# A change to a kernel

A Trainium2 kernel in raw Bass. Each change is traced through the code before it is run; then its result is given, and at the end why.

## The inputs

From the reference program:

~~~python
D_MODEL = 1024
BATCH = 1
SEQ = 256
DEPTH = 1
LRU_HEADS = 8
LRU_WIDTH = D_MODEL // 2
LRU_HEAD_DIM = LRU_WIDTH // LRU_HEADS
LRU_CONV = 4
LRU_C = 8.0
ATTN_HEADS = 8
ATTN_WIDTH = D_MODEL // 2
HEAD_DIM = ATTN_WIDTH // ATTN_HEADS
MIX_WIDTH = LRU_WIDTH + ATTN_WIDTH
IN_WIDTH = 2 * LRU_WIDTH + 3 * ATTN_WIDTH
MOBA_BLOCK = 256
MOBA_TOPK = 3
Q_CHUNK = 32
D_FF = 2816
FFN_CONV = 3
EPS = 1e-6
kernel_name = 'hybrid_rglru_moba_convffn'
_drawn_inputs = setup_inputs
def setup_inputs(seed: int = 0) -> dict:
    key = jax.random.key(seed)
    ks = jax.random.split(key, 24)
    f32 = jnp.float32
    def nrm(k, shape, scale):
        return jax.random.normal(k, shape, f32) * scale
    def gain(k, n):
        return 1.0 + 0.05 * jax.random.normal(k, (DEPTH, n), f32)
    u = jax.random.uniform(ks[11], (DEPTH, LRU_WIDTH), f32, 0.9, 0.999)
    a_base = u ** (1.0 / LRU_C)
    return {
        'x': nrm(ks[0], (BATCH, SEQ, D_MODEL), 1.0),
        'mix_norm_g': gain(ks[1], D_MODEL),
        'w_in': nrm(ks[2], (DEPTH, D_MODEL, IN_WIDTH), D_MODEL ** -0.5),
        'lru_conv_w': nrm(ks[3], (DEPTH, LRU_CONV, LRU_WIDTH), LRU_CONV ** -0.5),
        'lru_conv_b': nrm(ks[4], (DEPTH, LRU_WIDTH), 0.02),
        'lru_w_a': nrm(ks[5], (DEPTH, LRU_HEADS, LRU_HEAD_DIM, LRU_HEAD_DIM), LRU_HEAD_DIM ** -0.5),
        'lru_b_a': nrm(ks[6], (DEPTH, LRU_WIDTH), 0.02),
        'lru_w_i': nrm(ks[7], (DEPTH, LRU_HEADS, LRU_HEAD_DIM, LRU_HEAD_DIM), LRU_HEAD_DIM ** -0.5),
        'lru_b_i': nrm(ks[8], (DEPTH, LRU_WIDTH), 0.02),
        'lru_lambda': jnp.log(a_base) - jnp.log1p(-a_base),
        'q_norm_g': gain(ks[9], HEAD_DIM),
        'k_norm_g': gain(ks[10], HEAD_DIM),
        'lru_out_g': gain(ks[12], LRU_WIDTH),
        'attn_out_g': gain(ks[13], ATTN_WIDTH),
        'w_out': nrm(ks[14], (DEPTH, MIX_WIDTH, D_MODEL), MIX_WIDTH ** -0.5),
        'ffn_norm_g': gain(ks[15], D_MODEL),
        'w_up': nrm(ks[16], (DEPTH, D_MODEL, 2 * D_FF), D_MODEL ** -0.5),
        'ffn_conv_w': nrm(ks[17], (DEPTH, FFN_CONV, 2 * D_FF), FFN_CONV ** -0.5),
        'ffn_conv_b': nrm(ks[18], (DEPTH, 2 * D_FF), 0.02),
        'w_down': nrm(ks[19], (DEPTH, D_FF, D_MODEL), D_FF ** -0.5),
    }
def setup_inputs(seed=0):
    import zlib
    import numpy as np
    out = dict(_drawn_inputs(seed))
    spreads = {}
    factors = {'lru_b_a': 21.553, 'lru_b_i': 8.0, 'ffn_conv_b': 4.836}
    for name, (base, spread) in spreads.items():
        noise = np.random.default_rng([zlib.crc32(name.encode()), seed]).standard_normal(out[name].shape)
        drawn = base * np.exp(spread * noise) if base else spread * noise
        out[name] = jnp.asarray(drawn.astype(out[name].dtype))
    for name, factor in factors.items():
        out[name] = (out[name] * factor).astype(out[name].dtype)
    return out
~~~

## The kernel

This version passes the check below. Parts that the changes do not touch are left out, as marked.

~~~python
from contextlib import ExitStack
import concourse.bass as bass
from concourse import mybir
F32 = mybir.dt.float32
F32R = mybir.dt.float32r
ACT = mybir.ActivationFunctionType
ALU = mybir.AluOpType
AX_X = mybir.AxisListType.X
P = 128
D_MODEL = 1024
SEQ = 256
LRU_WIDTH = 512
LRU_HEADS = 8
LRU_HEAD_DIM = LRU_WIDTH // LRU_HEADS
LRU_CONV = 4
LRU_C = 8.0
ATTN_WIDTH = 512
HEADS = 8
HEAD_DIM = ATTN_WIDTH // HEADS
# ... lines 20 to 22 left out
KC = D_MODEL // P
TT = SEQ // P
LC = LRU_WIDTH // P
STEPS = D_FF // P
# ... lines 27 to 37 stand in the diff
LOOP_UNITS = 3 * LOOP_STEPS
U_LOOP = U_FFN + 5
U_LAST = U_LOOP + LOOPS * LOOP_UNITS
UNITS = U_LAST + 1
DMAS = UNITS // 2
assert (STEPS - 2) % LOOP_STEPS == 0 and LOOP_UNITS % RING == 0 and LOOP_UNITS == 2 * RAW and UNITS % 2 == 0
MIX_G, CONV_W, CONV_B, B_A, B_I, LAMBDA = 0, 8, 24, 28, 32, 36
LRU_G, ATTN_G, FFN_G, Q_G, K_G = 40, 44, 48, 56, 57
FFN_W, FFN_B = 58, 58 + FFN_CONV * 2 * STEPS
N_PAR = FFN_B + 2 * STEPS
def build_layer(nc, x, stream, params, gates, out):
    with ExitStack() as ctx:
        def sb(name, shape, dt=F32):
            return ctx.enter_context(nc.sbuf_tensor(name, shape, dt))
        def sem(name):
            return ctx.enter_context(nc.semaphore(name))
        bank = [ctx.enter_context(nc.psum_tensor(f"bank{b}", [P, 512], F32)) for b in range(8)]
        raw = [sb(f"raw{r}", [P, 2 * UNIT]) for r in range(RAW)]
        w_hi = [sb(f"w_hi{r}", [P, UNIT], F32R) for r in range(RING)]
        w_lo = [sb(f"w_lo{r}", [P, UNIT], F32R) for r in range(RING)]
        x_tok = sb("x_tok", [P, TT, D_MODEL])
        h_hi = sb("h_hi", [P, KC, SEQ], F32R)
        h_lo = sb("h_lo", [P, KC, SEQ], F32R)
        mix_hi = sb("mix_hi", [P, KC, SEQ], F32R)
        mix_lo = sb("mix_lo", [P, KC, SEQ], F32R)
        xc = sb("xc", [P, LC, SEQ])
        gate_r = sb("gate_r", [P, LC, SEQ])
        gate_i = sb("gate_i", [P, LC, SEQ])
        decay = sb("decay", [P, LC, SEQ])
        tanh_a = sb("tanh_a", [P, LC, SEQ])
        ygate = sb("ygate", [P, LC, SEQ])
        qk_tok = sb("qk_tok", [P, 2 * TT, ATTN_WIDTH])
        q_T = sb("q_T", [P, LC, SEQ])
        k_T = sb("k_T", [P, LC, SEQ])
        v_tok = sb("v_tok", [P, TT, ATTN_WIDTH])
        p_T = sb("p_T", [P, HEADS, SCORES])
        act_hi = sb("act_hi", [P, 2, SEQ], F32R)
        act_lo = sb("act_lo", [P, 2, SEQ], F32R)
        neg_dist = sb("neg_dist", [P, SCORES])
        ident = sb("ident", [P, P])
        ones = sb("ones", [P, P])
        diag = sb("diag", [P, TT, P])
# ... lines 80 to 86 stand in the diff
        prod = [gate_i[:, j, :] for j in range(2)]
        y_attn = [q_T[:, :, :].rearrange("p c t -> p (c t)")[:, 0:512],
                  q_T[:, :, :].rearrange("p c t -> p (c t)")[:, 512:1024]]
        w_gate = p_T[:, 4:8, :].rearrange("p h s -> p (h s)")[:, 0:2 * LC * P].rearrange(
# ... lines 91 to 94 left out
        sq_tok = flat(p_T)[:, 2560:3072]
        eps = small[:, 0:1]
        x_ss, x_rms, x_rstd = small[:, 2:4], small[:, 4:6], small[:, 6:8]
        lam_u, lam_z, lam_z2, lam_s, log_c = (small[:, 8 + 4 * j:12 + 4 * j] for j in range(5))
        row_sum = small[:, 28:44].rearrange("p (h m) -> p h m", m=TT)
        neg_max = small[:, 44:60].rearrange("p (h m) -> p h m", m=TT)
        row_rec = small[:, 60:76].rearrange("p (h m) -> p h m", m=TT)
        q_scale = small[:, 76:80]
        y_rms, y_rstd = small[:, 80:82], small[:, 82:84]
# ... lines 104 to 107 left out
        qk_ss, qk_rms, qk_rstd = (small[:, 104 + 32 * j:136 + 32 * j].rearrange("p (g h) -> p g h", h=HEADS)
                                  for j in range(3))
        raw_landed = [sem(f"raw_landed{r}") for r in range(RAW)]
        x_landed = [sem(f"x_landed{m}") for m in range(TT)]
        par_landed, first_landed = sem("par_landed"), sem("first_landed")
        gates_landed = sem("gates_landed")
        out_stored = sem("out_stored")
        hi_done, lo_done, unit_used = sem("hi_done"), sem("lo_done"), sem("unit_used")
        consts = sem("consts")
# ... lines 117 to 123 stand in the diff
        gates_done, gates_read = sem("gates_done"), sem("gates_read")
        lam_exp, log_c_done = sem("lam_exp"), sem("log_c_done")
        decay_done, a2_done, one_m_a2, root_done = sem("decay_done"), sem("a2_done"), sem("one_m_a2"), sem("root_done")
# ... lines 127 to 133 stand in the diff
        scores, shifted, probs_done = sem("scores"), sem("shifted"), sem("probs_done")
        pT, pT_read = sem("pT"), sem("pT_read")
        o_done, attn_out, a_sq, a_rms_done, a_normed = (
            sem("o_done"), sem("attn_out"), sem("a_sq"), sem("a_rms_done"), sem("a_normed"))
        aT, aT_hi = sem("aT"), sem("aT_hi")
        wout_done, x2_done, f_sq, f_rms_done, f_rec, f_normed = (
            sem("wout_done"), sem("x2_done"), sem("f_sq"), sem("f_rms_done"), sem("f_rec"), sem("f_normed"))
        fT, fT_hi, fT_lo = sem("fT"), sem("fT_hi"), sem("fT_lo")
        up_base, conv_g_done, conv_v_done, gelu_done, act_ready = (
            sem("up_base"), sem("conv_g_done"), sem("conv_v_done"), sem("gelu_done"), sem("act_ready"))
        tap_g, tap_v, prod_done, act_hi_done = sem("tap_g"), sem("tap_v"), sem("prod_done"), sem("act_hi_done")
        chain = sem("chain")
        pool_chain = sem("pool_chain")
        down_done, final = sem("down_done"), sem("final")
        def raw_unit(u):
            return raw[(u // 2) % RAW][:, UNIT * (u % 2):UNIT * (u % 2 + 1)]
        def by_chunk(tile):
            return tile[:, :].rearrange("p (kc n) -> p kc n", kc=KC)
        def ffn_units(s):
            if s == 0:
# ... lines 154 to 165 stand in the diff
            return value if it is None else it * per + value
        block = ctx.enter_context(nc.Block())
        @block.sync
        def _(sp):
            x_t = x[0].rearrange("(m p) d -> m p d", p=P)
            for m in range(TT):
                sp.dma_start(x_tok[:, m, :], x_t[m]).then_inc(x_landed[m], 16)
            sp.dma_start(raw[0][:, 0:UNIT], stream[0, :, 0:UNIT]).then_inc(first_landed, 16)
            sp.dma_start(raw[0][:, UNIT:2 * UNIT], stream[0, :, UNIT:2 * UNIT]).then_inc(raw_landed[0], 16)
# ... lines 175 to 219 left out
        def _(act):
# ... lines 221 to 228 left out
            def his(*units):
                for u in units:
                    hi(u)
# ... lines 232 to 235 left out
            for m in range(TT):
# ... lines 237 to 240 left out
                act.activation(x_rms[:, m:m + 1], x_ss[:, m:m + 1], ACT.Sqrt, bias=eps,
                               scale=1.0 / D_MODEL).then_inc(x_rms_done, 1)
            act.wait_ge(x_rec, 1)
            act.activation(x_norm[0], x_tok[:, 0, :], ACT.Copy, scale=x_rstd[:, 0:1]).then_inc(x_normed, 1)
            his(0)
            act.wait_ge(par_landed, 16)
            for kc in range(KC):
# ... lines 248 to 364 stand in the diff
                    act.wait_ge(x2_done, 2 * m + n + 1)
                    if m or n:
                        act.wait_ge(f_sq, 2 * m + n)
                    act.activation(sq_tok, x_tok[:, m, 512 * n:512 * (n + 1)], ACT.Square,
                                   accum_out=f_ss[:, 2 * m + n:2 * m + n + 1]).then_inc(f_sq, 1)
                act.wait_ge(f_added, m + 1)
                act.activation(f_rms[:, m:m + 1], f_sum[:, m:m + 1], ACT.Sqrt, bias=eps,
                               scale=1.0 / D_MODEL).then_inc(f_rms_done, 1)
                act.wait_ge(f_rec, m + 1)
                act.activation(x_norm[m][:, 0:512], x_tok[:, m, 0:512], ACT.Copy,
                               scale=f_rstd[:, m:m + 1]).then_inc(f_normed, 1)
# ... lines 376 to 407 left out
        def _(dve):
            links = [0]
            def link(ins):
                links[0] += 1
# ... lines 412 to 418 stand in the diff
                for u in units:
                    lo(u)
            def make_diag(rms, rstd, m, done):
                link(dve.reciprocal(rstd[:, m:m + 1], rms[:, m:m + 1]))
                dve.tensor_scalar(diag[:, m, :], ident[:, :], rstd[:, m:m + 1], None, ALU.mult).then_inc(done, 1)
# ... lines 424 to 426 left out
            for m in range(TT):
                dve.wait_ge(x_rms_done, m + 1)
                dve.reciprocal(x_rstd[:, m:m + 1], x_rms[:, m:m + 1]).then_inc(x_rec, 1)
            dve.wait_ge(x_rec, TT)
            dve.tensor_scalar(x_norm[1], x_tok[:, 1, :], x_rstd[:, 1:2], None, ALU.mult).then_inc(x_normed, 1)
            los(0)
            for kc in range(KC):
# ... lines 434 to 443 stand in the diff
            link(dve.tensor_tensor(lam_z, lam_u, lam_z2, ALU.mult))
            link(dve.tensor_tensor(lam_z2, lam_z, lam_z, ALU.mult))
            link(dve.tensor_scalar(lam_s, lam_z2, 1.0 / 17, None, ALU.mult))
            for k in range(7, 0, -1):
                link(dve.scalar_tensor_tensor(lam_s, lam_s, 1.0 / (2 * k + 1), lam_z2, ALU.add, ALU.mult))
            link(dve.scalar_tensor_tensor(lam_s, lam_s, 1.0, lam_z, ALU.add, ALU.mult))
# ... lines 450 to 563 stand in the diff
                    half = slice(512 * n, 512 * (n + 1))
                    if m == TT - 1 and n == 1:
# ... lines 566 to 572 stand in the diff
                                  ALU.add).then_inc(f_added, 1)
                dve.wait_ge(f_rms_done, m + 1)
                dve.reciprocal(f_rstd[:, m:m + 1], f_rms[:, m:m + 1]).then_inc(f_rec, 1)
                dve.wait_ge(f_rec, m + 1)
                dve.tensor_scalar(x_norm[m][:, 512:1024], x_tok[:, m, 512:1024], f_rstd[:, m:m + 1], None,
                                  ALU.mult).then_inc(f_normed, 1)
            for kc in range(KC):
                if kc % 2 == 0:
                    dve.wait_ge(fT_hi, kc + 2)
# ... lines 582 to 619 left out
            ffn_taps(STEPS - 1, 1, tap_v, conv_v_done)
            ffn_act(STEPS - 1)
            for m in range(TT):
# ... lines 623 to 629 stand in the diff
            def three(acc, lhs_hi, lhs_lo, rhs_hi, rhs_lo, first, last):
                pe.matmul(acc, lhs_hi, rhs_hi, start=first, stop=False)
                pe.matmul(acc, lhs_hi, rhs_lo, start=False, stop=False)
                return pe.matmul(acc, lhs_lo, rhs_hi, start=False, stop=last)
            def split(u, it=None):
                pe.wait_ge(lo_done, at_pass(it, LOOP_UNITS, u + 1))
            def cols_unit(u, acc, h_ready=None, it=None):
                split(u, it)
                whi, wlo = by_chunk(w_hi[u % RING]), by_chunk(w_lo[u % RING])
                for kc in range(KC):
                    if h_ready is not None:
                        pe.wait_ge(h_ready, kc + 1)
# ... lines 642 to 651 stand in the diff
                                    w_hi[u % RING][:, cols], w_lo[u % RING][:, cols], kc == 0, kc == KC - 1)
                ins.then_inc(unit_used, 1)
            def down_like(u, banks, m, lhs_hi, lhs_lo, first, last):
                tok = slice(P * m, P * (m + 1))
                return [three(banks[2 * m + n][:, :], lhs_hi[:, tok], lhs_lo[:, tok],
                              w_hi[u % RING][:, 512 * n:512 * (n + 1)], w_lo[u % RING][:, 512 * n:512 * (n + 1)],
                              first, last) for n in range(2)]
            pe.wait_ge(consts, 2)
            pe.wait_ge(x_normed, TT)
            for kc in range(KC):
# ... lines 662 to 688 stand in the diff
                if h == 0:
                    pe.wait_ge(qkT_read, LC)
# ... lines 691 to 742 stand in the diff
                for m in range(TT):
                    ins = out_unit(u, m)[-1]
# ... lines 745 to 763 stand in the diff
                pe.wait_ge(f_normed, 2 * m + 2)
                for kc in range(KC):
                    ins = pe.transpose(f_at(kc)[:, P * m:P * (m + 1)], x_norm[m][:, P * kc:P * (kc + 1)], ident[:, :])
                    if m == TT - 1 and kc % 2 == 1:
                        ins.then_inc(fT, 1)
            for m in range(TT):
# ... lines 770 to 777 stand in the diff
                    if m == 0 and j == KC - 1:
                        second.then_inc(wout_done, 1)
                    elif m == 1:
                        second.then_inc(unit_used, 1)
# ... lines 782 to 784 left out
            def ffn_up(s, it=None):
                for which, u in enumerate(ffn_units(s)[0:2]):
                    if s >= 2:
                        pe.wait_ge((conv_g_done, conv_v_done)[which], at_pass(it, LOOP_STEPS, s - 1))
                    cols_unit(u, up_bank(s, which)[:, 0:SEQ], fT_lo if s == 0 and which == 0 else None, it)
            def ffn_down(s, u, it=None):
# ... lines 791 to 797 stand in the diff
                            end.then_inc(down_done, 1)
                if s < STEPS - 1:
                    ends[-1].then_inc(unit_used, 1)
# ... lines 801 to 809 left out
def lay_out(v, np):
    def by_channels(w, col, width, n):
        part = w[:, col:col + width].reshape(KC, P, n, P)
        return part.transpose(2, 1, 0, 3).reshape(n, P, UNIT)
# ... lines 814 to 816 left out
    w_in, w_up = v["w_in"][0], v["w_up"][0]
    gate_units = by_channels(w_up, 0, D_FF, STEPS)
    value_units = by_channels(w_up, D_FF, D_FF, STEPS)
    down_units = by_rows(v["w_down"][0], STEPS)
    ffn = [gate_units[0], value_units[0]]
    for s in range(1, STEPS):
# ... lines 823 to 831 stand in the diff
        np.stack(ffn)])
    stream = units.reshape(DMAS, 2, P, UNIT).transpose(0, 2, 1, 3).reshape(DMAS, P, 2 * UNIT)
    rows = [v["mix_norm_g"], v["lru_conv_w"], v["lru_conv_b"], v["lru_b_a"], v["lru_b_i"], v["lru_lambda"],
# ... lines 835 to 838 left out
    for g, w in enumerate((v["lru_w_a"][0], v["lru_w_i"][0])):
        for h in range(LRU_HEADS):
            at = LRU_HEAD_DIM * (h % 2)
# ... lines 842 to 859 left out
~~~

## The check

Each version is built for the chip and then run in the instruction-level simulator with its race detector on. The run must end, and the outputs must be finite and agree with the reference within bounds. A version can fail by a data race, a semaphore race, a deadlock, NaN or inf, wrong values, a read of memory that it has not written, or a refusal by the build. The simulator fills memory that was never written with NaN and refuses most reads of bytes that still belong to an earlier tile.

## Change 1, to the kernel above

~~~diff
--- before.py
+++ after.py
@@ -27,11 +27,13 @@
 UNIT = 1024
 RAW = 6
 RING = 6
+P_SLOTS = 5
 MASKED = -3.0e38
 KEYS = [P, 2 * P]
 KEY_AT = [0, P]
 SCORES = sum(KEYS)
-U_X, U_Q, U_K, U_Y, U_V, U_O = 0, 4, 8, 12, 16, 20
+U_Q, U_K, U_X, U_Y, U_V, U_O = 0, 4, 8, 12, 16, 20
+VECTOR_HI = range(18, 23)
 U_FFN = 28
 LOOP_STEPS = 4
 LOOPS = (STEPS - 2) // LOOP_STEPS
@@ -80,7 +82,7 @@
         par = sb("par", [P, N_PAR])
         small = sb("small", [P, 200])
         probs = [qk_tok[:, :, :].rearrange("p a b -> p (a b)")[:, SCORES * j:SCORES * (j + 1)]
-                 for j in range(4)]
+                 for j in range(P_SLOTS)]
         conv_g = [xc[:, j, :] for j in range(2)]
         conv_v = [xc[:, 2 + j, :] for j in range(2)]
         gelu_g = [gate_r[:, j, :] for j in range(2)]
@@ -117,7 +119,7 @@
         dist_done = sem("dist_done")
         warm, x_normed = sem("warm"), sem("x_normed")
         x_sq, x_sq_1 = sem("x_sq"), sem("x_sq_1")
-        q_scale_done, f_added = sem("q_scale_done"), sem("f_added")
+        own_hi, q_scale_done, f_added = sem("own_hi"), sem("q_scale_done"), sem("f_added")
         x_rms_done, x_rec = sem("x_rms_done"), sem("x_rec")
         xT, hT_hi, hT_lo = sem("xT"), sem("hT_hi"), sem("hT_lo")
         conv_base, conv_done = sem("conv_base"), sem("conv_done")
@@ -127,7 +129,7 @@
         lru_in, scan_done = sem("lru_in"), sem("scan_done")
         ygate_done, y_done, y_sq = sem("ygate_done"), sem("y_done"), sem("y_sq")
         y_sum, y_rms_done, y_diag, y_bc = sem("y_sum"), sem("y_rms_done"), sem("y_diag"), sem("y_bc")
-        y_scaled, mix_ready = sem("y_scaled"), sem("mix_ready")
+        mix_ready = sem("mix_ready")
         qk_sq, qk_sum, qk_rms_done, qk_norm = sem("qk_sq"), sem("qk_sum"), sem("qk_rms_done"), sem("qk_norm")
         qkT, qkT_read = sem("qkT"), sem("qkT_read")
         v_ready = sem("v_ready")
@@ -154,12 +156,18 @@
                 return [U_FFN, U_FFN + 1]
             return [U_FFN + 3 * s - 1 + k for k in range(3)]
         def up_bank(s, which):
-            return bank[(0, 1, 4, 5)[2 * (s % 2) + which]]
-        DOWN = (2, 3, 6, 7)
-        O_ACC = (0, 1, 4, 5)
-        QK_T = (2, 3, 4, 5)
+            return bank[(0, 1, 6, 7)[2 * (s % 2) + which]]
+        Q_ACC, K_ACC, X_ACC = bank[0:2], bank[2:4], bank[4:8]
+        Y_ACC, V_ACC = bank[2:4], bank[4:6]
+        QK_T = bank[0:4]
+        S_BANK, P_BANK = bank[0:2], bank[6:8]
+        Y_NORM, O_BANK, A_T = bank[3], bank[2:4], bank[4:6]
+        O_ACC = (bank[0], bank[1], bank[6], bank[7])
+        DOWN = (bank[4], bank[5], bank[2], bank[3])
+        def hi_count(u):
+            return u + 1 - sum(v <= u for v in VECTOR_HI)
         def f_at(kc):
-            return bank[DOWN[kc // 2]][:, SEQ * (kc % 2):SEQ * (kc % 2 + 1)]
+            return DOWN[kc // 2][:, SEQ * (kc % 2):SEQ * (kc % 2 + 1)]
         def slope(h):
             return 2.0 ** (-8.0 * (h + 1) / HEADS)
         def at_pass(it, per, value):
@@ -248,117 +256,112 @@
                 act.wait_ge(xT, kc + 1)
                 act.activation(h_hi[:, kc, :], bank[kc][:, 0:SEQ], ACT.Copy,
                                scale=par[:, MIX_G + kc:MIX_G + kc + 1]).then_inc(hT_hi, 1)
+                if kc == 3:
+                    his(1)
+            his(2, 3, 4, 5, 6, 7, 8)
+            def squares(g, acc, last_unit):
+                act.wait_ge(unit_used, last_unit + 1)
+                if g >= 1:
+                    act.wait_ge(qk_sum, g)
+                act.activation(sq_tok, acc[:, :], ACT.Square).then_inc(qk_sq, 1)
+            def roots(g):
+                act.wait_ge(qk_sum, g + TT)
+                act.activation(qk_rms[:, g:g + TT, :], qk_ss[:, g:g + TT, :], ACT.Sqrt, bias=eps,
+                               scale=1.0 / HEAD_DIM).then_inc(qk_rms_done, 1)
+            def conv_first(c):
+                act.wait_ge(unit_used, U_X + c + 1)
+                w3 = CONV_W + (LRU_CONV - 1) * LC + c
+                act.activation(xc[:, c, :], X_ACC[c][:, 0:SEQ], ACT.Identity, bias=par[:, CONV_B + c:CONV_B + c + 1],
+                               scale=par[:, w3:w3 + 1]).then_inc(conv_base, 1)
+            def exps(h):
+                act.wait_ge(shifted, h + 1)
+                for m in range(TT):
+                    part = slice(KEY_AT[m], KEY_AT[m] + KEYS[m])
+                    act.activation(probs[h % P_SLOTS][:, part], probs[h % P_SLOTS][:, part], ACT.Exp, scale=-1.0,
+                                   bias=neg_max[:, h, m:m + 1],
+                                   accum_out=row_sum[:, h, m:m + 1]).then_inc(probs_done, 1)
+            def p_out(h):
+                act.wait_ge(pT, h + 1)
+                act.activation(p_T[:, h, :], P_BANK[h % 2][:, 0:SCORES], ACT.Copy).then_inc(pT_read, 1)
+            squares(0, Q_ACC[0], U_K - 1)
+            squares(1, Q_ACC[1], U_K - 1)
+            roots(0)
+            his(9, 10, 11, 12)
+            squares(2, K_ACC[0], U_X - 1)
+            squares(3, K_ACC[1], U_X - 1)
+            roots(2)
+            his(13, 14)
+            conv_first(0)
+            his(15)
+            conv_first(1)
+            act.wait_ge(q_scale_done, 1)
+            for c in range(LC):
+                act.wait_ge(qkT, c + 1)
+                act.activation(q_T[:, c, :], QK_T[c][:, 0:SEQ], ACT.Copy, scale=q_scale[:, c:c + 1])
+                act.activation(k_T[:, c, :], QK_T[c][:, SEQ:2 * SEQ], ACT.Copy,
+                               scale=par[:, K_G:K_G + 1]).then_inc(qkT_read, 1)
+            his(16)
             act.activation(lam_z, par[:, LAMBDA:LAMBDA + LC], ACT.Abs).then_inc(lam_exp, 1)
-            his(1)
+            conv_first(2)
             act.wait_ge(lam_exp, 1)
             act.activation(lam_u, lam_z, ACT.Exp, scale=-1.0).then_inc(lam_exp, 1)
-            his(2, 3)
-            for c in range(LC):
-                act.wait_ge(unit_used, U_X + c + 1)
-                w3 = CONV_W + (LRU_CONV - 1) * LC + c
-                act.activation(xc[:, c, :], bank[c][:, 0:SEQ], ACT.Identity, bias=par[:, CONV_B + c:CONV_B + c + 1],
-                               scale=par[:, w3:w3 + 1]).then_inc(conv_base, 1)
-                his(U_Q + c)
-            his(8)
-            def squares(m, u, b):
-                act.wait_ge(unit_used, u)
-                if m >= 1:
-                    act.wait_ge(qk_sum, m)
-                act.activation(sq_tok, bank[b][:, :], ACT.Square).then_inc(qk_sq, 1)
-            squares(0, U_K, 4)
-            his(9)
-            squares(1, U_K, 5)
+            exps(0)
+            exps(1)
+            his(17)
+            conv_first(3)
+            exps(2)
+            exps(3)
             for c in range(LC):
                 act.wait_ge(gates_done, c + 1)
-                act.activation(gate_r[:, c, :], bank[c][:, 0:SEQ], ACT.Sigmoid,
+                act.activation(gate_r[:, c, :], X_ACC[c][:, 0:SEQ], ACT.Sigmoid,
                                bias=par[:, B_A + c:B_A + c + 1])
-                act.activation(gate_i[:, c, :], bank[c][:, SEQ:2 * SEQ], ACT.Sigmoid,
+                act.activation(gate_i[:, c, :], X_ACC[c][:, SEQ:2 * SEQ], ACT.Sigmoid,
                                bias=par[:, B_I + c:B_I + c + 1]).then_inc(gates_read, 1)
-                if c == 1:
-                    his(10)
-            his(11)
+            exps(4)
             act.wait_ge(log_c_done, 1)
             act.wait_ge(gates_read, LC)
             for c in range(LC):
                 act.activation(decay[:, c, :], gate_r[:, c, :], ACT.Exp, scale=log_c[:, c:c + 1])
                 act.activation(tanh_a[:, c, :], gate_r[:, c, :], ACT.Tanh,
                                scale=log_c[:, c:c + 1]).then_inc(decay_done, 1)
-            his(12)
             act.wait_ge(decay_done, LC)
             act.activation(flat(gate_r), flat(decay), ACT.Square).then_inc(a2_done, 1)
-            squares(2, U_Y, 6)
-            his(13)
-            squares(3, U_Y, 7)
-            act.wait_ge(qk_sum, 4)
-            act.activation(qk_rms, qk_ss, ACT.Sqrt, bias=eps, scale=1.0 / HEAD_DIM).then_inc(qk_rms_done, 1)
+            p_out(0)
+            p_out(1)
+            exps(5)
+            exps(6)
+            exps(7)
             act.wait_ge(one_m_a2, 1)
             act.activation(flat(tanh_a), flat(tanh_a), ACT.Sqrt, scale=-1.0).then_inc(root_done, 1)
-            his(14, 15)
-            act.wait_ge(q_scale_done, 1)
-            for c in range(LC):
-                act.wait_ge(qkT, c + 1)
-                act.activation(q_T[:, c, :], bank[QK_T[c]][:, 0:SEQ], ACT.Copy, scale=q_scale[:, c:c + 1])
-                act.activation(k_T[:, c, :], bank[QK_T[c]][:, SEQ:2 * SEQ], ACT.Copy,
-                               scale=par[:, K_G:K_G + 1]).then_inc(qkT_read, 1)
-                if c == 1:
-                    his(16)
-            his(17)
+            p_out(2)
+            p_out(3)
             for j in range(2):
                 act.wait_ge(unit_used, U_Y + 2 * j + 2)
-                act.activation(ygate[:, 2 * j:2 * j + 2, :], bank[j][:, :].rearrange("p (c t) -> p c t", c=2),
+                act.activation(ygate[:, 2 * j:2 * j + 2, :], Y_ACC[j][:, :].rearrange("p (c t) -> p c t", c=2),
                                ACT.Gelu_apprx_tanh).then_inc(ygate_done, 1)
-            def exps(h):
-                act.wait_ge(shifted, h + 1)
-                for m in range(TT):
-                    part = slice(KEY_AT[m], KEY_AT[m] + KEYS[m])
-                    act.activation(probs[h % 4][:, part], probs[h % 4][:, part], ACT.Exp, scale=-1.0,
-                                   bias=neg_max[:, h, m:m + 1],
-                                   accum_out=row_sum[:, h, m:m + 1]).then_inc(probs_done, 1)
-            def p_out(h):
-                act.wait_ge(pT, h + 1)
-                act.activation(p_T[:, h, :], bank[2 + h % 2][:, 0:SCORES], ACT.Copy).then_inc(pT_read, 1)
-            exps(0)
-            exps(1)
-            his(18)
+            for h in range(4, HEADS):
+                p_out(h)
             act.wait_ge(y_done, 1)
             act.activation(flat(xc), flat(ygate), ACT.Square).then_inc(y_sq, 1)
-            his(19)
-            p_out(0)
-            p_out(1)
-            exps(2)
-            exps(3)
-            his(20)
-            p_out(2)
-            p_out(3)
-            exps(4)
-            exps(5)
-            his(21)
-            p_out(4)
-            p_out(5)
-            his(22)
-            exps(6)
-            exps(7)
+            his(23, 24)
             act.wait_ge(y_sum, 1)
-            act.activation(y_rms, bank[2][:, 0:TT], ACT.Sqrt, bias=eps, scale=1.0 / LRU_WIDTH).then_inc(y_rms_done, 1)
-            his(23)
-            p_out(6)
-            p_out(7)
+            act.activation(y_rms, Y_NORM[:, 0:TT], ACT.Sqrt, bias=eps, scale=1.0 / LRU_WIDTH).then_inc(y_rms_done, 1)
+            his(25)
             for m in range(TT):
                 act.wait_ge(unit_used, U_O)
-                act.activation(v_tok[:, m, :], bank[6 + m][:, :], ACT.Copy).then_inc(v_ready, 1)
-            his(24)
+                act.activation(v_tok[:, m, :], V_ACC[m][:, :], ACT.Copy).then_inc(v_ready, 1)
+            his(26)
             for m in range(TT):
                 act.wait_ge(attn_out, m + 1)
                 act.activation(sq_tok, y_attn[m], ACT.Square, accum_out=a_ss[:, m:m + 1]).then_inc(a_sq, 1)
                 act.wait_ge(a_sq, m + 1)
                 act.activation(a_rms[:, m:m + 1], a_ss[:, m:m + 1], ACT.Sqrt, bias=eps,
                                scale=1.0 / ATTN_WIDTH).then_inc(a_rms_done, 1)
-            his(25)
+            his(27)
             for c in range(LC):
                 act.wait_ge(aT, c // 2 + 1)
-                act.activation(mix_hi[:, LC + c, :], bank[2 + c // 2][:, SEQ * (c % 2):SEQ * (c % 2 + 1)], ACT.Copy,
+                act.activation(mix_hi[:, LC + c, :], A_T[c // 2][:, SEQ * (c % 2):SEQ * (c % 2 + 1)], ACT.Copy,
                                scale=par[:, ATTN_G + c:ATTN_G + c + 1]).then_inc(aT_hi, 1)
-            his(26, 27)
             for m in range(TT):
                 hi(U_FFN + m)
                 for n in range(2):
@@ -412,7 +415,13 @@
                 ins.then_inc(chain, 1)
                 dve.wait_ge(chain, links[0])
             def lo(u, it=None):
-                dve.wait_ge(hi_done, at_pass(it, LOOP_UNITS, u + 1))
+                if u in VECTOR_HI:
+                    dve.wait_ge(raw_landed[(u // 2) % RAW], 16 * (u // 2 // RAW + 1))
+                    dve.wait_ge(unit_used, u - RING + 1)
+                    dve.tensor_copy(w_hi[u % RING][:, :], raw_unit(u)).then_inc(own_hi, 1)
+                    dve.wait_ge(own_hi, u - VECTOR_HI[0] + 1)
+                else:
+                    dve.wait_ge(hi_done, at_pass(it, LOOP_UNITS, hi_count(u)))
                 dve.tensor_tensor(w_lo[u % RING][:, :], raw_unit(u), w_hi[u % RING][:, :].bitcast(F32),
                                   ALU.subtract).then_inc(lo_done, 1)
             def los(*units):
@@ -434,10 +443,65 @@
                 dve.wait_ge(hT_hi, kc + 1)
                 dve.scalar_tensor_tensor(h_lo[:, kc, :], bank[kc][:, 0:SEQ], par[:, MIX_G + kc:MIX_G + kc + 1],
                                          h_hi[:, kc, :].bitcast(F32), ALU.mult, ALU.subtract).then_inc(hT_lo, 1)
-            los(1)
+                if kc == 3:
+                    los(1)
+            los(2, 3)
             dve.wait_ge(dist_done, TT + HEADS)
             dve.tensor_scalar(q_scale, q_scale, par[:, Q_G:Q_G + 1], None, ALU.mult).then_inc(q_scale_done, 1)
-            los(2)
+            los(4, 5, 6, 7, 8)
+            def head_sums(g):
+                dve.wait_ge(qk_sq, g + 1)
+                dve.tensor_reduce(qk_ss[:, g, :], sq_tok.rearrange("p (h d) -> p h d", h=HEADS), AX_X,
+                                  ALU.add).then_inc(qk_sum, 1)
+            def head_norms(g, acc):
+                dve.wait_ge(qk_rms_done, g // TT + 1)
+                link(dve.reciprocal(qk_rstd[:, g:g + TT, :], qk_rms[:, g:g + TT, :]))
+                for m in range(TT):
+                    dve.tensor_tensor(qk_tok[:, g + m, :].rearrange("p (h d) -> p h d", h=HEADS),
+                                      acc[m][:, :].rearrange("p (h d) -> p h d", h=HEADS),
+                                      qk_rstd[:, g + m, :].unsqueeze(2).to_broadcast([P, HEADS, HEAD_DIM]),
+                                      ALU.mult).then_inc(qk_norm, 1)
+            def conv_rest(c):
+                dve.wait_ge(conv_base, c + 1)
+                for back in range(1, LRU_CONV):
+                    col = CONV_W + (LRU_CONV - 1 - back) * LC + c
+                    tap = dve.scalar_tensor_tensor(xc[:, c, back:SEQ], X_ACC[c][:, 0:SEQ - back],
+                                                   par[:, col:col + 1], xc[:, c, back:SEQ], ALU.mult, ALU.add)
+                    if back < LRU_CONV - 1:
+                        link(tap)
+                tap.then_inc(conv_done, 1)
+            def shift(h):
+                dve.wait_ge(scores, h + 1)
+                if h == 0:
+                    dve.wait_ge(dist_done, TT)
+                if h >= P_SLOTS:
+                    dve.wait_ge(pT, h - P_SLOTS + 1)
+                for m in range(TT):
+                    part = slice(KEY_AT[m], KEY_AT[m] + KEYS[m])
+                    ins = dve.tensor_tensor_reduce(probs[h % P_SLOTS][:, part], S_BANK[h % 2][:, part],
+                                                   neg_dist[:, part], -slope(h), 3.4e38, ALU.add, ALU.min,
+                                                   neg_max[:, h, m:m + 1])
+                ins.then_inc(shifted, 1)
+            head_sums(0)
+            head_sums(1)
+            head_norms(0, Q_ACC)
+            los(9, 10, 11, 12)
+            head_sums(2)
+            head_sums(3)
+            head_norms(2, K_ACC)
+            los(13)
+            conv_rest(0)
+            los(14)
+            conv_rest(1)
+            los(15)
+            shift(0)
+            shift(1)
+            conv_rest(2)
+            los(16)
+            shift(2)
+            shift(3)
+            conv_rest(3)
+            los(17)
             dve.wait_ge(lam_exp, 2)
             link(dve.tensor_scalar(lam_z, lam_u, 2.0, None, ALU.add))
             link(dve.reciprocal(lam_z2, lam_z))
@@ -450,114 +514,63 @@
             link(dve.tensor_scalar(lam_p, par[:, LAMBDA:LAMBDA + LC], -1.0, 0.0, ALU.mult, ALU.max))
             link(dve.scalar_tensor_tensor(lam_p, lam_s, 2.0, lam_p, ALU.mult, ALU.add))
             dve.tensor_scalar(log_c, lam_p, -LRU_C, None, ALU.mult).then_inc(log_c_done, 1)
-            los(3)
-            for c in range(LC):
-                dve.wait_ge(conv_base, c + 1)
-                for back in range(1, LRU_CONV):
-                    col = CONV_W + (LRU_CONV - 1 - back) * LC + c
-                    tap = dve.scalar_tensor_tensor(xc[:, c, back:SEQ], bank[c][:, 0:SEQ - back], par[:, col:col + 1],
-                                                   xc[:, c, back:SEQ], ALU.mult, ALU.add)
-                    if back < LRU_CONV - 1:
-                        link(tap)
-                tap.then_inc(conv_done, 1)
-                los(U_Q + c)
-            def head_sums(g):
-                dve.wait_ge(qk_sq, g + 1)
-                dve.tensor_reduce(qk_ss[:, g, :], sq_tok.rearrange("p (h d) -> p h d", h=HEADS), AX_X,
-                                  ALU.add).then_inc(qk_sum, 1)
-            los(8)
-            head_sums(0)
-            los(9)
-            head_sums(1)
-            los(10)
+            shift(4)
+            los(18)
             dve.wait_ge(gates_read, LC)
             dve.wait_ge(conv_done, LC)
             dve.tensor_tensor(flat(gate_i), flat(gate_i), flat(xc), ALU.mult).then_inc(lru_in, 1)
-            los(11, 12)
+            los(19)
             dve.wait_ge(a2_done, 1)
             dve.scalar_tensor_tensor(flat(tanh_a), flat(gate_r), 1.0, flat(tanh_a), ALU.add,
                                      ALU.mult).then_inc(one_m_a2, 1)
-            head_sums(2)
-            los(13)
-            head_sums(3)
-            dve.wait_ge(qk_rms_done, 1)
-            link(dve.reciprocal(qk_rstd, qk_rms))
-            for g in range(2 * TT):
-                dve.tensor_tensor(qk_tok[:, g, :].rearrange("p (h d) -> p h d", h=HEADS),
-                                  bank[4 + g][:, :].rearrange("p (h d) -> p h d", h=HEADS),
-                                  qk_rstd[:, g, :].unsqueeze(2).to_broadcast([P, HEADS, HEAD_DIM]),
-                                  ALU.mult).then_inc(qk_norm, 1)
-            los(14)
+            shift(5)
+            shift(6)
+            shift(7)
+            los(20)
             dve.wait_ge(root_done, 1)
             dve.wait_ge(lru_in, 1)
             link(dve.tensor_tensor(flat(gate_r), flat(tanh_a), flat(gate_i), ALU.mult))
-            los(15)
             for c in range(LC):
                 dve.tensor_tensor_scan(tanh_a[:, c, :], decay[:, c, :], gate_r[:, c, :], 0.0, ALU.mult,
                                        ALU.add).then_inc(scan_done, 1)
-            los(16, 17)
+            los(21)
             dve.wait_ge(ygate_done, 2)
             dve.wait_ge(scan_done, LC)
             dve.tensor_tensor(flat(ygate), flat(tanh_a), flat(ygate), ALU.mult).then_inc(y_done, 1)
-            def shift(h):
-                dve.wait_ge(scores, h + 1)
-                if h == 0:
-                    dve.wait_ge(dist_done, TT)
-                if h >= 4:
-                    dve.wait_ge(pT, h - 3)
-                for m in range(TT):
-                    part = slice(KEY_AT[m], KEY_AT[m] + KEYS[m])
-                    ins = dve.tensor_tensor_reduce(probs[h % 4][:, part], bank[4 + h % 2][:, part], neg_dist[:, part],
-                                                   -slope(h), 3.4e38, ALU.add, ALU.min, neg_max[:, h, m:m + 1])
-                ins.then_inc(shifted, 1)
-            shift(0)
-            shift(1)
-            los(18)
-            shift(2)
-            shift(3)
-            los(19)
-            shift(4)
-            shift(5)
-            los(20)
-            shift(6)
-            shift(7)
-            los(21)
+            los(22, 23, 24)
             dve.wait_ge(consts, 2)
             dve.wait_ge(y_rms_done, 1)
             for m in range(TT):
                 make_diag(y_rms, y_rstd, m, y_diag)
-            los(22)
+            los(25)
             dve.wait_ge(y_bc, 1)
             for c in range(LC):
-                dve.scalar_tensor_tensor(decay[:, c, :], ygate[:, c, :], par[:, LRU_G + c:LRU_G + c + 1],
-                                         bank[2][:, SEQ:2 * SEQ], ALU.mult, ALU.mult).then_inc(y_scaled, 1)
-            dve.wait_ge(y_scaled, LC)
-            link(dve.tensor_copy(mix_hi[:, 0:LC, :], decay[:, :, :]))
-            dve.tensor_tensor(mix_lo[:, 0:LC, :], decay[:, :, :], mix_hi[:, 0:LC, :].bitcast(F32),
-                              ALU.subtract).then_inc(mix_ready, 1)
-            los(23)
+                link(dve.scalar_tensor_tensor(decay[:, c, :], ygate[:, c, :], par[:, LRU_G + c:LRU_G + c + 1],
+                                              Y_NORM[:, SEQ:2 * SEQ], ALU.mult, ALU.mult))
+                link(dve.tensor_copy(mix_hi[:, c, :], decay[:, c, :]))
+                dve.tensor_tensor(mix_lo[:, c, :], decay[:, c, :], mix_hi[:, c, :].bitcast(F32),
+                                  ALU.subtract).then_inc(mix_ready, 1)
             dve.wait_ge(probs_done, HEADS * TT)
             link(dve.reciprocal(row_rec, row_sum))
-            los(24)
+            los(26)
             dve.wait_ge(o_done, 1)
             for m in range(TT):
                 dve.tensor_tensor(y_attn[m].rearrange("p (h d) -> p h d", h=HEADS),
-                                  bank[6 + m][:, :].rearrange("p (h d) -> p h d", h=HEADS),
+                                  O_BANK[m][:, :].rearrange("p (h d) -> p h d", h=HEADS),
                                   row_rec[:, :, m:m + 1].to_broadcast([P, HEADS, HEAD_DIM]),
                                   ALU.mult).then_inc(attn_out, 1)
             for m in range(TT):
                 dve.wait_ge(a_rms_done, m + 1)
                 link(dve.reciprocal(a_rstd[:, m:m + 1], a_rms[:, m:m + 1]))
                 dve.tensor_scalar(y_attn[m], y_attn[m], a_rstd[:, m:m + 1], None, ALU.mult).then_inc(a_normed, 1)
-            los(25)
+            los(27)
             for j in range(2):
                 dve.wait_ge(aT_hi, 2 * j + 2)
                 for c in (2 * j, 2 * j + 1):
-                    dve.scalar_tensor_tensor(mix_lo[:, LC + c, :], bank[2 + j][:, SEQ * (c % 2):SEQ * (c % 2 + 1)],
+                    dve.scalar_tensor_tensor(mix_lo[:, LC + c, :], A_T[j][:, SEQ * (c % 2):SEQ * (c % 2 + 1)],
                                              par[:, ATTN_G + c:ATTN_G + c + 1],
                                              mix_hi[:, LC + c, :].bitcast(F32),
                                              ALU.mult, ALU.subtract).then_inc(mix_ready, 1)
-            los(26, 27)
             for m in range(TT):
                 lo(U_FFN + m)
                 for n in range(2):
@@ -566,7 +579,7 @@
                         dve.wait_ge(unit_used, U_FFN)
                     else:
                         dve.wait_ge(wout_done, 2 * m + n + 1)
-                    dve.tensor_tensor(x_tok[:, m, half], x_tok[:, m, half], bank[O_ACC[2 * m + n]][:, :],
+                    dve.tensor_tensor(x_tok[:, m, half], x_tok[:, m, half], O_ACC[2 * m + n][:, :],
                                       ALU.add).then_inc(x2_done, 1)
                 dve.wait_ge(f_sq, 2 * m + 2)
                 dve.tensor_tensor(f_sum[:, m:m + 1], f_ss[:, 2 * m:2 * m + 1], f_ss[:, 2 * m + 1:2 * m + 2],
@@ -623,7 +636,7 @@
                 for n in range(2):
                     half = slice(512 * n, 512 * (n + 1))
                     dve.wait_ge(down_done, 2 * m + n + 1)
-                    dve.tensor_tensor(x_tok[:, m, half], x_tok[:, m, half], bank[DOWN[2 * m + n]][:, :],
+                    dve.tensor_tensor(x_tok[:, m, half], x_tok[:, m, half], DOWN[2 * m + n][:, :],
                                       ALU.add).then_inc(final, 1)
         @block.tensor
         def _(pe):
@@ -642,10 +655,12 @@
                     ins = three(acc, whi[:, kc, :], wlo[:, kc, :], h_hi[:, kc, :], h_lo[:, kc, :],
                                 kc == 0, kc == KC - 1)
                 ins.then_inc(unit_used, 1)
-            def rows_unit(u, first_unit, banks):
+            def rows_unit(u, first_unit, banks, h_ready=None):
                 split(u)
                 for k in range(2):
                     kc, cols = 2 * (u - first_unit) + k, slice(512 * k, 512 * (k + 1))
+                    if h_ready is not None:
+                        pe.wait_ge(h_ready, max(kc + 1, len(banks)))
                     for m in range(TT):
                         tok = slice(P * m, P * (m + 1))
                         ins = three(banks[m][:, :], h_hi[:, kc, tok], h_lo[:, kc, tok],
@@ -662,27 +677,9 @@
                 for m in range(TT):
                     ins = pe.transpose(bank[kc][:, P * m:P * (m + 1)], x_norm[m][:, P * kc:P * (kc + 1)], ident[:, :])
                 ins.then_inc(xT, 1)
-            for c in range(LC):
-                cols_unit(U_X + c, bank[c][:, 0:SEQ], hT_lo)
-            for j in range(4):
-                rows_unit(U_Q + j, U_Q, bank[4:6])
-            pe.wait_ge(gates_landed, 16)
-            for c in range(LC):
-                pe.wait_ge(conv_done, c + 1)
-                pe.matmul(bank[c][:, 0:SEQ], w_gate[:, 0, c, :], xc[:, c, :], start=True, stop=True)
-                pe.matmul(bank[c][:, SEQ:2 * SEQ], w_gate[:, 1, c, :], xc[:, c, :], start=True,
-                          stop=True).then_inc(gates_done, 1)
-            for j in range(4):
-                rows_unit(U_K + j, U_K, bank[6:8])
-            pe.wait_ge(gates_read, LC)
-            for c in range(LC):
-                cols_unit(U_Y + c, bank[c // 2][:, SEQ * (c % 2):SEQ * (c % 2 + 1)])
             def transpose_qk(c):
-                if c == 0:
-                    pe.wait_ge(qk_norm, 2 * TT)
                 for g in range(2 * TT):
-                    ins = pe.transpose(bank[QK_T[c]][:, P * g:P * (g + 1)], qk_tok[:, g, P * c:P * (c + 1)],
-                                       ident[:, :])
+                    ins = pe.transpose(QK_T[c][:, P * g:P * (g + 1)], qk_tok[:, g, P * c:P * (c + 1)], ident[:, :])
                 ins.then_inc(qkT, 1)
             def score(h):
                 c, rows_h = h // 2, slice(HEAD_DIM * (h % 2), HEAD_DIM * (h % 2 + 1))
@@ -691,52 +688,82 @@
                 if h >= 2:
                     pe.wait_ge(shifted, h - 1)
                 for m in range(TT):
-                    ins = pe.matmul(bank[4 + h % 2][:, KEY_AT[m]:KEY_AT[m] + KEYS[m]],
+                    ins = pe.matmul(S_BANK[h % 2][:, KEY_AT[m]:KEY_AT[m] + KEYS[m]],
                                     q_T[rows_h, c, P * m:P * (m + 1)], k_T[rows_h, c, 0:KEYS[m]],
                                     start=True, stop=True)
                 ins.then_inc(scores, 1)
             def transpose_p(h):
                 pe.wait_ge(probs_done, TT * (h + 1))
+                if h == 0:
+                    pe.wait_ge(gates_read, LC)
                 if h >= 2:
                     pe.wait_ge(pT_read, h - 1)
-                if h == 6:
-                    pe.wait_ge(y_scaled, LC)
                 for b in range(SCORES // P):
-                    ins = pe.transpose(bank[2 + h % 2][:, P * b:P * (b + 1)], probs[h % 4][:, P * b:P * (b + 1)],
+                    ins = pe.transpose(P_BANK[h % 2][:, P * b:P * (b + 1)], probs[h % P_SLOTS][:, P * b:P * (b + 1)],
                                        ident[:, :])
                 ins.then_inc(pT, 1)
+            def gates_product(c):
+                pe.wait_ge(conv_done, c + 1)
+                pe.matmul(X_ACC[c][:, 0:SEQ], w_gate[:, 0, c, :], xc[:, c, :], start=True, stop=True)
+                pe.matmul(X_ACC[c][:, SEQ:2 * SEQ], w_gate[:, 1, c, :], xc[:, c, :], start=True,
+                          stop=True).then_inc(gates_done, 1)
+            def y_unit(c):
+                cols_unit(U_Y + c, Y_ACC[c // 2][:, SEQ * (c % 2):SEQ * (c % 2 + 1)])
+            for j in range(4):
+                rows_unit(U_Q + j, U_Q, Q_ACC, hT_lo)
+            for j in range(4):
+                rows_unit(U_K + j, U_K, K_ACC)
+            cols_unit(U_X, X_ACC[0][:, 0:SEQ])
+            cols_unit(U_X + 1, X_ACC[1][:, 0:SEQ])
+            pe.wait_ge(qk_norm, 2 * TT)
             for c in range(LC):
                 transpose_qk(c)
-            for h in range(2):
-                score(h)
-            for j in range(4):
-                rows_unit(U_V + j, U_V, bank[6:8])
-                if j < 3:
-                    score(2 * j + 2)
-                    score(2 * j + 3)
-                    transpose_p(2 * j)
-                    transpose_p(2 * j + 1)
+            cols_unit(U_X + 2, X_ACC[2][:, 0:SEQ])
+            score(0)
+            score(1)
+            cols_unit(U_X + 3, X_ACC[3][:, 0:SEQ])
+            score(2)
+            score(3)
+            y_unit(0)
+            pe.wait_ge(gates_landed, 16)
+            for c in range(LC):
+                gates_product(c)
+            score(4)
+            y_unit(1)
+            transpose_p(0)
+            transpose_p(1)
+            score(5)
+            y_unit(2)
+            transpose_p(2)
+            transpose_p(3)
+            score(6)
+            score(7)
+            y_unit(3)
+            transpose_p(4)
+            transpose_p(5)
+            rows_unit(U_V, U_V, V_ACC)
+            transpose_p(6)
+            transpose_p(7)
+            rows_unit(U_V + 1, U_V, V_ACC)
+            rows_unit(U_V + 2, U_V, V_ACC)
             pe.wait_ge(y_sq, 1)
-            pe.wait_ge(pT_read, 5)
             for m in range(TT):
                 for c in range(LC):
-                    ins = pe.matmul(bank[2][:, m:m + 1], xc[:, c, P * m:P * (m + 1)], ones[:, 0:1],
+                    ins = pe.matmul(Y_NORM[:, m:m + 1], xc[:, c, P * m:P * (m + 1)], ones[:, 0:1],
                                     start=(c == 0), stop=(c == LC - 1))
             ins.then_inc(y_sum, 1)
+            rows_unit(U_V + 3, U_V, V_ACC)
             pe.wait_ge(y_diag, TT)
             for m in range(TT):
-                ins = pe.matmul(bank[2][:, SEQ + P * m:SEQ + P * (m + 1)], ones[:, :], diag[:, m, :],
+                ins = pe.matmul(Y_NORM[:, SEQ + P * m:SEQ + P * (m + 1)], ones[:, :], diag[:, m, :],
                                 start=True, stop=True)
             ins.then_inc(y_bc, 1)
-            transpose_p(6)
-            transpose_p(7)
             def out_unit(u, m):
                 kc = u - U_O
-                return down_like(u, [bank[b] for b in O_ACC], m, mix_hi[:, kc, :], mix_lo[:, kc, :],
-                                 kc == 0, kc == KC - 1)
-            pe.wait_ge(ygate_done, 2)
+                pe.wait_ge(mix_ready, kc + 1)
+                return down_like(u, O_ACC, m, mix_hi[:, kc, :], mix_lo[:, kc, :], kc == 0, kc == KC - 1)
             pe.wait_ge(shifted, HEADS)
-            pe.wait_ge(mix_ready, 1)
+            pe.wait_ge(pT_read, HEADS)
             for j in range(LC):
                 u = U_O + j
                 split(u)
@@ -745,19 +772,19 @@
                 ins.then_inc(unit_used, 1)
                 if j == 0:
                     pe.wait_ge(v_ready, TT)
-                    pe.wait_ge(pT_read, HEADS)
+                    pe.wait_ge(mix_ready, LC)
                     for h in range(HEADS):
                         dst = slice(HEAD_DIM * h, HEAD_DIM * (h + 1))
-                        pe.matmul(bank[6][:, dst], p_T[:, h, 0:P], v_tok[:, 0, dst], start=True, stop=True)
-                        pe.matmul(bank[7][:, dst], p_T[:, h, P:2 * P], v_tok[:, 0, dst], start=True, stop=False)
-                        ins = pe.matmul(bank[7][:, dst], p_T[:, h, 2 * P:3 * P], v_tok[:, 1, dst],
+                        pe.matmul(O_BANK[0][:, dst], p_T[:, h, 0:P], v_tok[:, 0, dst], start=True, stop=True)
+                        pe.matmul(O_BANK[1][:, dst], p_T[:, h, P:2 * P], v_tok[:, 0, dst], start=True, stop=False)
+                        ins = pe.matmul(O_BANK[1][:, dst], p_T[:, h, 2 * P:3 * P], v_tok[:, 1, dst],
                                         start=False, stop=True)
                     ins.then_inc(o_done, 1)
             pe.wait_ge(a_normed, TT)
             for c in range(LC):
                 for m in range(TT):
                     at = SEQ * (c % 2) + P * m
-                    ins = pe.transpose(bank[2 + c // 2][:, at:at + P], y_attn[m][:, P * c:P * (c + 1)], ident[:, :])
+                    ins = pe.transpose(A_T[c // 2][:, at:at + P], y_attn[m][:, P * c:P * (c + 1)], ident[:, :])
                 if c % 2 == 1:
                     ins.then_inc(aT, 1)
             def transpose_f(m):
@@ -770,8 +797,6 @@
                 for j in range(LC, KC):
                     u = U_O + j
                     split(u)
-                    if m == 0:
-                        pe.wait_ge(mix_ready, 1 + j - LC + 1)
                     first, second = out_unit(u, m)
                     if j == KC - 1:
                         first.then_inc(wout_done, 1)
@@ -791,7 +816,7 @@
                 split(u, it)
                 pe.wait_ge(act_ready, at_pass(it, LOOP_STEPS, s + 1))
                 for m in range(TT):
-                    ends = down_like(u, [bank[b] for b in DOWN], m, act_hi[:, s % 2, :], act_lo[:, s % 2, :],
+                    ends = down_like(u, DOWN, m, act_hi[:, s % 2, :], act_lo[:, s % 2, :],
                                      s == 0, s == STEPS - 1)
                     if s == STEPS - 1:
                         for end in ends:
@@ -823,9 +848,9 @@
         ffn += [gate_units[s], value_units[s], down_units[s - 1]]
     ffn.append(down_units[STEPS - 1])
     units = np.concatenate([
-        by_channels(w_in, 0, LRU_WIDTH, LC),
         by_rows(w_in[:, 1024:1536], 4),
         by_rows(w_in[:, 1536:2048], 4),
+        by_channels(w_in, 0, LRU_WIDTH, LC),
         by_channels(w_in, LRU_WIDTH, LRU_WIDTH, LC),
         by_rows(w_in[:, 2048:2560], 4),
         by_rows(v["w_out"][0], KC),
~~~

### Trace

1. The hunks, in order.
- Constants: `P_SLOTS = 5`; units reordered Q 0-3, K 4-7, X 8-11, Y 12-15, V 16-19, O 20-27; `VECTOR_HI = range(18, 23)`.
- `probs`: five slots of SCORES=384 columns in `qk_tok`.
- Semaphores: `own_hi` added, `y_scaled` removed.
- Banks: named lists; `DOWN` is banks 4,5,2,3, `O_ACC` is 0,1,6,7, up banks are 0,1,6,7; `hi_count`.
- ACT: reordered; `his` omits 18 to 22.
- DVE: `lo` copies hi itself for 18 to 22; the mixer is reordered; `mix_ready` per chunk.
- PE: new order of units, transposes, scores and gates; waits moved.
- Layout: stream order Q, K, X, Y, V, O.

2. Space and layout. `qk_tok` holds 4*512=2048 columns; five slots take 1920, so they fit. `by_rows` Q, K, then `by_channels` X, Y, then `by_rows` V, O matches the unit constants.

3. Does the hi count stay right? `hi_count(17)`=18, `hi_count(22)`=23-5=18, `hi_count(23)`=19, `hi_count(27)`=23, `hi_count(28)`=24. ACT issues 0..17, 23..27 and then 28, which matches if `hi` increments once per unit. In the loop, `at_pass(it, 24, hi_count(u))` adds 24 per pass, and no vector unit lies there. The body of `hi`, with its raw and ring waits, is left out; any wait it makes on `lo_done` or `unit_used` cannot be seen.

4. Vector hi. Unit 18: raw slot 9%6=3, `16 * (9 // 6 + 1)`=32. Slot 3 carries DMA 3 and then 9, so 32 is right. Units 20 and 22 use slots 4 and 5, also 32. `unit_used >= u-5`: for 18 it is 13, meaning units 0..12 are done and ring slot 0 is free of unit 12. For 22 it is 17, and unit 16 is done. `own_hi` reaches 1..5 in turn on one engine. Raw[0]'s `first_landed` split concerns unit 0 only: raw_landed[0] is 16 after DMA 0's second half and 32 after DMA 6; these units do not use slot 0.
The raw slot refill waits are in SP's left-out code, probably `lo_done`; each lo follows its hi, so that count covers the hi reads as well.

5. PE unit order against ring and counts. Order: Q0-3, K4-7, X8, X9, transposes, X10, scores 0,1, X11, scores 2,3, Y12, gates, Y13, Y14, Y15, V16, V17, V18, V19, O20... It is monotonic, so `unit_used` counts hold. hi(u) needs `unit_used >= u-5`.

6. Banks at the front. xT uses banks 0..7. Q unit 0 writes banks 0,1 with `start`, after `max(kc+1, 2)`: kc=0 waits hT_lo 2, so chunks 0 and 1 were read by DVE, and by ACT before that (DVE waits hT_hi). Later kc wait kc+1, up to 8 at unit 3. K units write banks 2,3 after hT_lo=8. X uses 4..7, also after 8. At kc=3, `his(1)` and `los(1)` come between; PE unit 1 needs chunks 2,3, so no cycle arises. `los(2,3)` after all chunks follows `his(2..)`.

7. squares and sums. `squares(0, Q_ACC[0], 3)` waits `unit_used` 4, meaning Q is done. `his(2..8)` before it: hi(8) needs unit_used 3. PE reaches unit 2 after lo 2 and hT_lo up to 6, fine. DVE: los(4..8), then head_sums. q_scale needs `dist_done` TT+HEADS, on Pool, as before. `squares(1)` waits qk_sum 1: DVE sums once qk_sq 1. sq_tok is single-buffered: squares(2) waits qk_sum 2. `sq_tok` lies in p_T columns 2560:3072, which is head 6's end and head 7; p_out(6) on ACT comes after all qk_sum because of the roots(2) wait. The region `w_gate`, p_T heads 4-7, columns 0:1024 of that span, ends at 1536+1024=2560, so it does not meet sq_tok.

8. Does p_out(4) overwrite w_gate before the gates finish? p_out(4) waits pT 5; transpose_p(4) on PE follows the gates, and transpose_p(0) waits gates_read 4. The pT increment is on a later matmul, and the tensor page states matmuls complete in order. Closed.

9. roots(0) waits qk_sum 2, `roots(2)` waits 4. DVE: head_norms(0) waits qk_rms_done 1, writes qk_tok g 0,1; head_norms(2) waits 2. ACT after roots(0): his(9..12) needs unit_used 4..7. DVE los(9..12) before head_sums(2); PE unit 7 needs lo 8. hi(12) needs unit 6 done. No cycle. The slice `qk_rstd[:, g:g+TT, :]` is two rows of an in-range tile.
After K, X8 and X9 need lo 9 and 10. Then `qk_norm >= 4`, and transposes into banks 0..3: Q_ACC and K_ACC were read by ACT squares before qk_sq, then by DVE norms. ACT's reads precede qk_norm through qk_sq. Closed.

10. DVE after head_norms(2): los(13), conv_rest(0), los(14), conv_rest(1), los(15), shift(0). hi(13) needs unit_used 8: K done. hi(14) needs 9: X8 done. conv_first(0) waits 9. his(15) needs 10: X9 done. conv_first(1) waits 10. los(15) follows hi 15. Then ACT drains qkT: PE transposes need only qk_norm. ACT then his(16) needs unit_used 11: X10, which needs lo 10 (lo_done 11), available. conv_first(2) waits 11. score(0) needs qkT_read 4. shift(0), shift(1), then conv_rest(2). exps(0) follows conv_first(2). his(17) needs 12: X11 after scores 0,1, no shift needed. score(2) waits shifted 1. conv_first(3) waits 12. Then exps(2), exps(3). DVE los(16), shift(2), shift(3), conv_rest(3), los(17). No cycle.

11. Do the score banks collide with the qkT readers? score(0) writes bank 0, score(1) bank 1, after `qkT_read >= LC`. ACT signals after the k_T copy only; the q_T copy precedes it in the strict-FIFO queue, and k's completion following q's is the queue's order. q_T itself is read by score; q's write being complete by k's increment rests on that FIFO. The Trainium skill says in-order issue but no plain completion statement; this pairing appears in the removed lines as well, unchanged.

12. Probs slots over qk_tok. shift(0) writes columns 0:384 while PE must have finished reading qk_tok; scores>=1 comes after transposes, in order. shift(5) waits pT 1 and writes slot 0: transpose_p(0) done, which itself waited probs_done 2. shift(6) waits pT 2, shift(7) pT 3. PE: score(5) comes after transpose_p(0),(1), waits shifted 4; score(6) shifted 5. shift(4) on DVE waits scores 5.
S_BANK overwrite: score(h) waits shifted h-1, the reader of h-2. The exps read probs, not `S_BANK`.

13. Y12 into Y_ACC[0]=bank 2, columns 0:256. Its previous contents are qkT chunk 2, read by ACT before qkT_read 4, which score(0) waited. Bank 3 likewise. Gates rewrite X_ACC[c] from columns 0 after conv_done c+1; conv_first read earlier via conv_base. PE: gates_product(3) needs conv_rest(3), which needs shift(3), which needs score(3): issued earlier. Y12 needs lo 12. OK. conv_done's tap increments only after chained predecessors.

14. ACT: gate sigmoids, then exps(4). exps(4) waits shift(4), which follows the lam chain on DVE: lam_exp 2 was produced earlier. score(4) follows the gates. log_c_done then holds. DVE: shift(4), los(18): unit_used 13 = Y12, done. gates_read 4; conv_done 4. Then los(19): unit_used 14 = Y13, needing lo 13. a2_done: ACT after decay. Then shift(5): score(5) needs transpose_p(1), probs 4, gates_read. shift(5) needs scores 6. fine. score(6) is after Y14, transposes 2,3: transpose_p(2) waits pT_read 1, ACT p_out(0) sits after a2_done, before exps(5). Transpose_p(3) waits pT_read 2, p_out(1). ACT exps(5) waits shift(5): ok. exps(6) waits shift(6): score(6) waits shifted 5. exps(7): score(7) waits shifted 6. No dependence on p_out(2). shift(7) waits pT 3: transpose_p(2) earlier than score(7). Good.

15. DVE one_m_a2 precedes shift(5..7), so root proceeds after exps(7). los(20) waits unit_used 15 = Y14 done. Then root_done. ACT: p_out(2),(3), ygate: unit_used 14 and 16; Y15 follows score(7), needing lo 15. PE transpose_p(4) waits pT_read 3, fine; transpose_p(5) pT_read 4.
V16 into bank 4: gates were read, gates_read waited at transpose_p(0). V16 needs lo 16. transpose_p(6) waits pT_read 5: p_out(4) on ACT after ygate. V17 needs lo 17; V18 lo 18. los(21): unit_used 16 = Y15. y_done after ygate_done 2.

16. ACT: p_out(4..7), y_done, y_sq writes xc (gates and lru_in finished with it; lru_in read on DVE precedes y_done). his(23, 24): hi(23) needs unit_used 18 = V17; hi(24) needs 19 = V18 (lo 18). DVE los(22): needs 17; los(23,24) follow. y_sum: PE waits y_sq after V18, writes Y_NORM = bank 3, columns 0:2. Bank 3 was Y_ACC[1], read by ygate (y_done chain) . Closed. ACT y_rms waits y_sum; PE V19 needs lo 19. his(25) needs unit_used 20 = V19, no dependence on y_diag. DVE diag then los(25). y_bc then runs on PE: bank 3 columns 256:512; y_rms read finished via y_diag, closed for bank conflict.

17. ACT v_ready waits 20. his(26) needs unit_used 21 = O20. O20 on PE: `shifted 8`, `pT_read 8`, lo 20, then `mix_ready 1` from DVE. `O_ACC` banks 0,1,6,7: scores read, P read. DVE's mix_lo chunk needs y_bc; mix loop runs after los(25). O20 only does m=?; the lines `for m in range(TT)` then `unit_used`. Good. After j==0: v_ready 2, mix_ready 4, O_BANK = banks 2,3: Y_NORM reads all finished. Bank 2's ygate read is covered by y chain. Row 21 needs lo 21, etc. DVE: los(26) needs ACT hi 26 after O20; then o_done. O_ACC has `start` only at kc==0, each n one bank, one open group per bank: OK. O_BANK[1] head groups: start clears the bank's bits, but heads close in turn, so only finished data loses bits. Head h's second matmul accumulates before the next head starts.

18. y_attn writes q_T: score reads finished by `o_done` order. ACT a_sq uses sq_tok in p_T heads 6,7, while PE reads p_T until o_done; attn_out follows o_done. Good. PE continues O21..O23, needs lo 21..23. a_normed. his(27): unit_used 22 = O21. A_T = banks 4,5: V_ACC read by ACT, v_ready waited. DVE los(27) then aT_hi. In DVE `los(27)` comes before the aT_hi wait, ACT his(27) before aT copies. Fine.

19. O24..27: out_unit for m=0 waits mix_ready kc+1 = 5..8; the total is 4+4=8. Needs lo 24..27. Inner order: m=0 pass over j 24..27, then m=1 with unit_used. transpose_f uses DOWN banks 4,5,2,3: f_at(0..3) in banks 4,5, which were A_T and read by DVE before mix_ready 8. f_at(4..7) in 2,3 = O_BANK, read before attn_out. All needed `mix_ready` 8 by the m=0 pass. hi(28), hi(29): unit_used 23, 24. unit 23 gives 24. Fine; hi(29) in m=1 too.

20. FFN: up bank s=0: 0,1; s=1: 6,7. O_ACC 0,1,6,7 must be read by DVE x2_done before the FFN up. `fT_lo` is waited by the first unit only, and f norms follow x2_done; fT_lo 8 covers it. DOWN starts at s==0 on banks 4,5,2,3: f_at reads finished by fT_lo 8, and ACT's before. The first unit waits chunk kc+1 progressively but writes bank 0, which is not f_at. Closed. Left-out conv code reads `up_bank`, which is returned as a bank. Whether any left-out line still indexes `bank[DOWN[...]]` or uses `rows_unit` is not seen; the f readers use `f_at`.

21. Operand rules. `tensor_copy` F32 to F32R on DVE in SBUF: same form as `mix_hi` before. mix chunk copies are linked. `decay` is rewritten after the scan: scan_done 4 was waited before y_done on the same engine. head_norms reads one PSUM input. In `lo`, two SBUF inputs start at partition 0.

22. `y_diag`/`diag` and the removed `mix_ready` wait at 8: covered. Removed `y_scaled` wait at transpose 6 guarded bank 2, which P_BANK no longer uses. `ygate_done` wait before O: replaced through mix_ready. P_BANK 6,7 was X_ACC[2..3], guarded by gates_read.

23. Weighing: every bank handover, ring slot and wait cycle closed. The riskiest new access is the DVE hi copy into `w_hi[u % RING]`, closed by `dve.wait_ge(unit_used, u - RING + 1)` and the `raw_landed` 32 count. The remaining doubt is left-out code: SP's refill waits and `hi`. If a refill waits on a raw `hi_done` count, it would be off by five. The forecast is a pass.

Verdict before the run: it passes the check (chance of passing: 77 in 100).

### Result

The version passed the check.

## Why change 1 passed

A near version failed with a data race:

~~~text
PsumBankConflict: PSUM bank conflict (core 0): PE WRITE(bank1) and the earlier Activation READ(bank1) both use PSUM bank 1, partitions 0-31, and nothing orders them: the earlier instruction is Activation instruction #8 and engine PE is only synchronized with Activation instructions through #7.
Prior Instruction I-203 : ACT Activation wait:S[xT]>=2 out=[dt.float32r@h_hi_set+256:[[2048, 128], [1, 256]]] in=[dt.float32@bank1_set:[[512, 128], [1, 256]], 0, dt.float32@par_set+1:[[234, 128], [1, 1]], 0] func=ActivationFunctionType.Copy  update:S[hT_hi]++1
[cut]
~~~

From that version to this one:

~~~diff
--- before.py
+++ after.py
@@ -661,5 +661,5 @@
                     kc, cols = 2 * (u - first_unit) + k, slice(512 * k, 512 * (k + 1))
                     if h_ready is not None:
-                        pe.wait_ge(h_ready, kc + 1)
+                        pe.wait_ge(h_ready, max(kc + 1, len(banks)))
                     for m in range(TT):
                         tok = slice(P * m, P * (m + 1))
~~~

The change puts the Q units first. `rows_unit(U_Q + j, U_Q, Q_ACC, hT_lo)` writes banks 0 and 1 in its first trip, one bank per `m`. Those banks still hold the transposed chunks 0 and 1, which Activation and then Vector read. At `kc = 0`, `max(kc + 1, len(banks))` is 2. Vector's second `hT_lo` follows its own wait for `hT_hi` 2, so both engines' reads of both banks are ordered first. The next binding wait is `kc + 1` from `kc = 2` on.

The near version waits for 1, which covers chunk 0 alone. The message names the pair: a PE WRITE of bank1 and Activation I-203, which reads bank1, waits `S[xT]>=2`, writes h_hi+256 (chunk 1) and makes an `hT_hi` increment. PE was synchronized through Activation #7 and I-203 is #8, one instruction short.

The X units, which came first before the change, wrote `bank[c]` singly under the same growing wait: bank 0 at count 1, and banks 1 to 3 only after chunk 8 of unit 0. That is why `kc + 1` sufficed there.

The deciding rule comes from the message. The Trainium skill's page "PSUM — Partial Sum Buffer" agrees: a TensorE write and a ScalarE read on one bank and quadrant at once raise an error and the reads return wrong data.

The trace in hindsight. The forecast was right. Step 6 decided it: "kc=0 waits hT_lo 2, so chunks 0 and 1 were read by DVE, and by ACT before that". The near run confirms that dependency.

Step 3 is false in "adds 24 per pass": `LOOP_UNITS` is `3 * LOOP_STEPS`, which is 12, so `at_pass` adds 12 per pass; the conclusion of that step does not depend on it. Step 22 is false in "the removed `mix_ready` wait at 8": the removed wait was `1 + j - LC + 1`, which reaches 5 at j = 7. The 8 is the new `kc + 1`.

Steps 3, 4, 20 and 23 rest on left-out lines: the body of `hi`, the SP refill waits and the conv readers. The pass settles them for the simulator only. Step 11's doubt about completion of the `q_T` copy was met by no error; the chip is not settled.

Step 23 named the Vector hi copy as riskiest; the bank 1 handover in step 6 was the tighter one.

To carry over. When a change moves a multi-bank matmul unit to the front, count which banks its first trip writes, and check that the first wait covers the last reader of every one of them, not only the chunk that trip consumes.
